# A change to a kernel

A Trainium2 kernel in raw Bass. Each change is traced through the code before it is run; then its result is given, and at the end why.

## The inputs

From the reference program:

~~~python
D_MODEL = 1024
BATCH = 1
SEQ = 512
DEPTH = 1
DEC_BATCH = 1
DEC_SEQ = 1024
PAST_LEN = 128
N_MEM = 256
GRID_W = 64
HEAD_DIM = 64
D_MIX = D_MODEL
D_SGU = D_MIX // 2
SGU_HEADS = D_SGU // HEAD_DIM
D_NA = D_MIX - D_SGU
NA_HEADS = D_NA // HEAD_DIM
D_IN = 2 * D_SGU + 3 * D_NA
CHUNK = 128
NA_KH_MAX = 8
NA_KW = 16
NA_QCOLS = 16
NA_KCOLS = 2 * NA_KW
N_COL_BLOCKS = GRID_W // NA_QCOLS
XA_HEADS = 4
XA_HEAD_DIM = 128
D_XA = XA_HEADS * XA_HEAD_DIM
N_GROUPS = 4
EXPERTS_PER_GROUP = 8
N_EXPERTS = N_GROUPS * EXPERTS_PER_GROUP
TOP_K_IN_GROUP = 2
D_EXPERT = 128
EPS = 1e-6
kernel_name = 'hymba_gmlp_natten_hmoe_encoder'
_drawn_inputs = setup_inputs
def setup_inputs(seed: int = 0) -> dict:
    key = jax.random.key(seed)
    ks = jax.random.split(key, 32)
    nrm = lambda k, shape, s: jax.random.normal(k, shape, jnp.float32) * s
    gain = lambda k, shape: 1.0 + 0.02 * jax.random.normal(k, shape, jnp.float32)
    L = DEPTH
    return {
        'x_prompt': nrm(ks[0], (BATCH, SEQ, D_MODEL), 1.0),
        'x_sample': nrm(ks[1], (DEC_BATCH, DEC_SEQ, D_MODEL), 1.0),
        'mem_prompt': nrm(ks[2], (BATCH, N_MEM, D_MODEL), 1.0),
        'mem_sample': nrm(ks[3], (DEC_BATCH, N_MEM, D_MODEL), 1.0),
        'g_mix': gain(ks[4], (L, D_MODEL)),
        'w_in': nrm(ks[5], (L, D_MODEL, D_IN), D_MODEL ** -0.5),
        'g_sgu_v': gain(ks[6], (L, D_SGU)),
        'sgu_w': nrm(ks[7], (L, SGU_HEADS, CHUNK, CHUNK), CHUNK ** -0.5),
        'sgu_b': 1.0 + nrm(ks[8], (L, SGU_HEADS, CHUNK), 0.02),
        'na_rpb': nrm(ks[9], (L, NA_HEADS, 2 * NA_KH_MAX - 1, 2 * NA_KW - 1), 0.1),
        'g_out_a': gain(ks[10], (L, D_SGU)),
        'g_out_b': gain(ks[11], (L, D_NA)),
        'w_out': nrm(ks[12], (L, D_MIX, D_MODEL), D_MIX ** -0.5),
        'g_xattn': gain(ks[13], (L, D_MODEL)),
        'g_mem': gain(ks[14], (L, D_MODEL)),
        'w_xq': nrm(ks[15], (L, D_MODEL, D_XA), D_MODEL ** -0.5),
        'w_xkv': nrm(ks[16], (L, D_MODEL, 2 * D_XA), D_MODEL ** -0.5),
        'w_xo': nrm(ks[17], (L, D_XA, D_MODEL), D_XA ** -0.5),
        'g_moe': gain(ks[18], (L, D_MODEL)),
        'w_router_group': nrm(ks[19], (L, D_MODEL, N_GROUPS), D_MODEL ** -0.5),
        'w_router_expert': nrm(ks[20], (L, D_MODEL, N_EXPERTS), D_MODEL ** -0.5),
        'w_exp_gate': nrm(ks[21], (L, N_EXPERTS, D_MODEL, D_EXPERT), D_MODEL ** -0.5),
        'w_exp_up': nrm(ks[22], (L, N_EXPERTS, D_MODEL, D_EXPERT), D_MODEL ** -0.5),
        'w_exp_down': nrm(ks[23], (L, N_EXPERTS, D_EXPERT, D_MODEL), D_EXPERT ** -0.5),
        'g_final': gain(ks[24], (D_MODEL,)),
    }
def setup_inputs(seed=0):
    import zlib
    import numpy as np
    out = dict(_drawn_inputs(seed))
    spreads = {}
    factors = {'g_sgu_v': 3.302,
     'sgu_b': 3.382,
     'g_out_a': 2.897,
     'g_out_b': 2.825,
     'g_xattn': 8.0,
     'g_mem': 5.429,
     'g_final': 8.114,
     'g_moe': 8.0}
    for name, (base, spread) in spreads.items():
        noise = np.random.default_rng([zlib.crc32(name.encode()), seed]).standard_normal(out[name].shape)
        drawn = base * np.exp(spread * noise) if base else spread * noise
        out[name] = __import__('jax').numpy.asarray(drawn.astype(out[name].dtype))
    for name, factor in factors.items():
        out[name] = (out[name] * factor).astype(out[name].dtype)
    return out
~~~

## The kernel

This version passes the check below. Parts that the changes do not touch are left out, as marked.

~~~python
import concourse.bass as bass
from concourse import mybir
from contextlib import ExitStack
F32 = mybir.dt.float32
F32R = mybir.dt.float32r
I32 = mybir.dt.int32
ALU = mybir.AluOpType
ACT = mybir.ActivationFunctionType
AX = mybir.AxisListType.X
P = 128
D = 1024
KT = D // P
SEQ_P, SEQ_S = 512, 1024
T = SEQ_P + SEQ_S
NT = T // P
CH = 512
NCH = T // CH
N_MEM = 256
HALF = 512
NH = 8
HD = 64
NPAIR = NH // 2
GW = 64
KC = 32
QC = 16
QROWS = 4
GTOK = QROWS * GW
NKG = T // GTOK
KREL = 12
XH = 4
NG, EPG = 4, 8
NE = NG * EPG
FE = 128
# ... lines 34 to 40 left out
NOVER = (2 * T + NE * (P - 1)) // P - NE
NOVER += 4 - NOVER % 4
NBLK = NE + NOVER
RING = 8
def hymba_encoder(nc, a, y_prompt, y_sample):
    ctx = ExitStack()
    with ctx:
# ... lines 48 to 52 left out
        def at(kb, *shape, dt=F32):
            used[0] += 1
            base = nc.sbuf_base + (-nc.sbuf_base) % 32
            return nc.alloc_sbuf_tensor_at(f"at_{kb}_{used[0]}".replace(".", "_"), [P, *shape], dt, offset=base + int(kb * 1024))[:]
        bank = [ctx.enter_context(nc.psum_tensor(f"bank{i}", [P, 512], F32)) for i in range(8)]
        def dram(name, shape, dt=F32):
            return nc.dram_tensor(name, shape, dt, kind="Internal").ap()
        y_mix = dram("y_mix", [T, 2 * HALF])
# ... lines 61 to 63 left out
        y_exp = dram("y_exp", [NBLK * P, D])
# ... lines 65 to 99 left out
        qk = at(144, NH, T)
        vals = at(0, NKG * 4, HALF)
        q_diag = [at(132 + 2 * j, 4, 2, QROWS, QC) for j in range(2)]
        na_o = [at(136 + j, 4, HD) for j in range(2)]
        na_p = [at(138 + 3 * j, 2, KREL * KC) for j in range(2)]
        na_pT = [at(194 + 3 * j, 2, KREL * KC) for j in range(2)]
        H = at(0, NT, D)
        w_out = [at(48 + 16 * n, KT, HALF) for n in range(2)]
        w_out_hi = [at(kb, KT, HALF, dt=F32R) for kb in (80, 128)]
        w_out_lo = [at(48 + 16 * n, KT, HALF, dt=F32R) for n in range(2)]
        y_cat = [at(96 + 4 * j, D) for j in range(2)]
        x_res = [at(104 + 4 * j, D) for j in range(2)]
# ... lines 112 to 121 stand in the diff
        w_xq = at(80, KT, HALF)
        w_xo = at(144, XH, D)
        w_xo_hi = at(176, XH, D, dt=F32R)
        w_xo_lo = at(144, XH, D, dt=F32R)
        h_T = at(48, KT, CH)
        q_x = [at(160, XH, CH), at(96 + 24, XH, CH)]
        p_x = [at(72 + 2 * n, 2, N_MEM) for n in range(4)]
        pT_x = at(96, XH, 2, CH)
        o_hi, o_lo = at(64, XH, CH, dt=F32R), at(112, XH, CH, dt=F32R)
        r_T = [at(168 + 4 * j, KT, P) for j in range(2)]
        w_rt = at(202, KT, NG + NE)
        logit = at(203.25, NT, NG + NE)
# ... lines 134 to 137 left out
        zeros = at(206.5, 256)
# ... lines 139 to 153 left out
        before = at(184.25, P)
# ... lines 155 to 178 left out
        vals_here = [sem(f"vals_here_{n}") for n in range(NKG // 2)]
        v_stored, ya_stored = pair("v_stored"), pair("ya_stored")
        na_stored = pair("na_stored")
        const_made, ident_made, fill_made, bias_neg = (sem(n) for n in ("const_made", "ident_made", "fill_made", "bias_neg"))
# ... lines 183 to 190 left out
        hi_made, lo_made = sem("hi_made"), sem("lo_made")
        diag_zero, diag_ready, s_done, s_biased, s_min, p_exp, s_rcp = (
            sem(n) for n in ("diag_zero", "diag_ready", "s_done", "s_biased", "s_min", "p_exp", "s_rcp"))
        pt_done, pt_evac_s, pt_evac_v, o_done, o_evac = (
            sem(n) for n in ("pt_done", "pt_evac_s", "pt_evac_v", "o_done", "o_evac"))
        w_out_here, w_xkv_here, w_xq_here, w_xo_here, w_rt_here = (sem(n) for n in ("w_out_here", "w_xkv_here", "w_xq_here", "w_xo_here", "w_rt_here"))
        y_here, xr_here = pair("y_here"), pair("xr_here")
        yb_ready, yt_done = pair("yb_ready"), pair("yt_done")
        yT_evac, wo_done, h_added = sem("yT_evac"), sem("wo_done"), pair("h_added")
        mem_here = pair("mem_here")
        n_sq, n_eps, n_rs, n_ready, nt_done, nt_evac = (sem(n) for n in ("n_sq", "n_eps", "n_rs", "n_ready", "nt_done", "nt_evac"))
# ... lines 202 to 205 left out
        route, route_exp, exp_done, chosen, route_const, count_done, slot_ready = (
            sem(n) for n in ("route", "route_exp", "exp_done", "chosen", "route_const", "count_done", "slot_ready"))
# ... lines 208 to 213 left out
        y_sent, all_sent, unused_filled = pair("y_sent"), sem("all_sent"), sem("unused_filled")
        f_add, f_out = sem("f_add"), sem("f_out")
        yg_here, out_sent = pair("yg_here"), pair("out_sent")
        TPC = CH // P
        norms = [("mem", n) for n in range(4)] + [("h", t) for t in range(NT)] + [("moe", t) for t in range(NT)]
        groups = []
        stages = []
        def mm(*group):
            stages.append(("mm", len(groups)))
            groups.append(group)
        def T_of(*norm):
            stages.append(("T", norms.index(norm)))
        def interleave(*lists):
            longest = max(len(calls) for calls in lists)
            for n in range(longest):
                for calls in lists:
                    for m in range(n * len(calls) // longest, (n + 1) * len(calls) // longest):
                        calls[m][0](*calls[m][1:])
        def routing_of(tiles):
            calls = [(T_of, "moe", tiles[0])]
            for t, nxt in zip(tiles, tiles[1:]):
                calls += [(mm, "route", t), (T_of, "moe", nxt)]
            return calls + [(mm, "route", tiles[-1])]
        def S(n):
            stages.append(("S", n))
        def PT(n):
            stages.append(("PT", n))
        for n in range(4):
            T_of("mem", n)
        interleave([(mm, "k_mem", h) for h in range(XH)] + [(mm, "v_mem", n) for n in range(4)],
                   [(T_of, "h", n) for n in range(TPC)])
# ... lines 245 to 286 stand in the diff
            sq_at[n] = place["T", n - 2] + 1
        for n in range(1, len(norms)):
            pre_at[n] = place["T", n - 1]
        for n, (kind, t) in enumerate(norms):
            if kind == "moe":
                after = place["mm", groups.index(("xo", t, 1))] + 1
# ... lines 293 to 296 left out
        for k, st in enumerate(stages):
            order += [("sq", n) for n in range(len(norms)) if sq_at[n] == k]
# ... lines 299 to 324 left out
        NSTEP = 2 * NKG
        def na_steps():
            return [(2 * g + n, g, (2 * n, 2 * n + 1)) for g in range(NKG) for n in range(2)]
        def is_first(i, j):
            return isinstance(i, int) and i == 0 and j == 0
        W_UVV_PLACE = {1: 0, 0: 2, 2: 3}
        def split_x(t):
            return 1 if isinstance(t, int) and t == 0 else 3 + t
        def split_xT(n):
            return 3 + NT + (0 if n == 0 else n + 1)
        def split_w_qk(i, j):
            if is_first(i, j):
# ... lines 337 to 346 stand in the diff
            nc.scalar.activation(hi, x, ACT.Copy).then_inc(hi_made, 1)
        def make_lo(dve, place, lo, x, hi):
            dve.wait_ge(hi_made, place + 1)
            nc.vector.tensor_tensor(lo, x, hi.bitcast(F32), ALU.subtract).then_inc(lo_made, 1)
        def split_products(out, terms):
            for k, (w_hi, w_lo, x_hi, x_lo) in enumerate(terms):
# ... lines 353 to 356 left out
        def first_then_loop(eng, n, body):
            body(0)
            with eng.Fori(1, n) as i:
                body(i)
        def tiles(eng, body, pairs=NT // 2):
# ... lines 362 to 377 left out
        def _(sp):
# ... lines 379 to 382 left out
            sp.dma_start(w_uvv[1], w_in[:, :, HALF:2 * HALF]).then_inc(w_in_here[1], 16)
# ... lines 384 to 391 left out
            sp.dma_start(w_uvv[0], w_in[:, :, 0:HALF]).then_inc(w_in_here[0], 16)
            sp.dma_start(w_uvv[2], w_in[:, :, 4 * HALF:5 * HALF]).then_inc(w_in_here[2], 16)
            rpb = a["na_rpb"][0]
            sp.wait_ge(fill_made, 1)
            sp.dma_start(pad_t[0:NH * 15, 39:55], rpb.rearrange("h r c -> (h r) c")[:, 7:23]).then_inc(pad_here, 16)
            sp.wait_ge(pad_here, 16)
            sp.dma_start(rpb_pad, pad_t[0:NH * 15, :]).then_inc(pad_here, 16)
            sp.wait_ge(pad_here, 32)
            sp.wait_ge(fill_made, 2)
            pad = rpb_pad.rearrange("(h r) c -> h r c", r=15)
            spread = 0
            for qc in range(QC):
                dst = bias_src[qc:P:QC]
# ... lines 405 to 415 left out
            def channel_tiles(i):
                for j in range(2):
                    sp.wait_ge(qk_done[j], i)
                    sp.dma_start(w_qk[j], w_in[:, :, bass.ds(2 * HALF + (2 * i + j) * P, P)]).then_inc(w_qk_here[j], 16)
            def spread_bias(h):
                for qr in range(QROWS):
                    p0 = (h % 2) * HD + qr * QC
                    src = bias_src[h * QC:(h + 1) * QC]
                    sp.dma_start(na_bias[p0:p0 + QC, h // 2], src[:, :, 3 - qr:15 - qr]).then_inc(bias_here, 16)
                    sp.dma_start(na_bias_row[p0:p0 + QC, h // 2, :, qr:qr + 8], src[:, :, 3:11]).then_inc(bias_here, 16)
            sp.wait_ge(att_done, NT)
            channel_tiles(0)
            sp.wait_ge(bias_neg, 2)
            for h in range(NH // 2):
                spread_bias(h)
            channel_tiles(1)
            for h in range(NH // 2, NH):
# ... lines 433 to 442 stand in the diff
            for g in range(NKG):
# ... lines 444 to 477 stand in the diff
                for j in range(2):
# ... lines 479 to 487 stand in the diff
                one = slice(e, e + 1) if isinstance(e, int) else bass.ds(e, 1)
                sp.dma_start(w_gu[n][:, 0], a["w_exp_gate"][0, one].rearrange("e (k p) f -> p (e k) f", p=P)).then_inc(w_e_here[n], 16)
                sp.dma_start(w_gu[n][:, 1], a["w_exp_up"][0, one].rearrange("e (k p) f -> p (e k) f", p=P)).then_inc(w_e_here[n], 16)
# ... lines 491 to 496 stand in the diff
                sp.wait_ge(n_ready, n + 1)
                sp.dma_start(xn_moe[t * P:(t + 1) * P], hs[n % 2]).then_inc(xn_stored[n % 2], 16)
                if t == TPC - 1:
                    sp.wait_ge(mm_done, n_groups["q", NCH - 1, XH - 1] + 1)
# ... lines 501 to 505 left out
            with sp.Fori(0, NE // RING - 1) as r:
# ... lines 507 to 514 left out
            for t in range(NT):
# ... lines 516 to 519 left out
                for n in range(2):
                    sp.dma_start(y[2 * (t % 2) + n], out_st[t % 2][n * HD:(n + 1) * HD]).then_inc(out_sent[t % 2], 16)
# ... lines 522 to 525 left out
        def _(pool):
# ... lines 527 to 541 left out
            def load_x(rows, i, j):
                pool.wait_ge(xt_done[j], i)
                pool.dma_start(x_in[j], rows).then_inc(x_here[j], 16)
# ... lines 545 to 576 left out
            def head_pair(hp):
                for g in range(NKG):
                    pool.wait_ge(s_done, 2 * (NSTEP * hp + max(2 * g - 2, 0)))
                    for half in range(2):
                        rows = slice(half * HD, (half + 1) * HD)
                        q = qk[rows, hp, g * GTOK:(g + 1) * GTOK].rearrange("p (r n c) -> p n r c", n=4, c=QC)
                        pool.tensor_copy(q_diag[g % 2][rows, :, half], q).then_inc(diag_ready, 1)
# ... lines 584 to 632 left out
        def _(act):
# ... lines 634 to 659 left out
            def tile_work(i, j, last):
# ... lines 661 to 680 left out
                act.dma_start(v_att[bass.ds(t * P, P)], v_st[j]).then_inc(v_stored[j], 16)
# ... lines 682 to 689 left out
                for r in range(2):
                    dst = y_mix[bass.ds(i * GTOK, GTOK), 0:HALF].rearrange("(n r c) d -> n r c d", n=4, r=QROWS)
                    act.dma_start(dst[:, 2 * j + r], y_an[j][r * GW:(r + 1) * GW]).then_inc(ya_stored[j], 16)
# ... lines 693 to 697 left out
            for j in range(2):
                act.wait_ge(ya_stored[j], 16 * 2 * NT // 2)
# ... lines 700 to 710 left out
            def head_pair(hp):
                base = NSTEP * hp
                def exps(s):
                    width = len(NA_GROUPS[s // 2][0]) * P
                    act.wait_ge(s_min, base + s + 1)
                    for n in range(2):
                        p = na_p[s % 2][:, n, 0:width]
                        nc.scalar.activation(p, p, ACT.Exp, bias=na_st[:, 2 * (s % 2) + n:2 * (s % 2) + n + 1], scale=-1.0,
                                             accum_out=na_st[:, 4 + 2 * (s % 2) + n:5 + 2 * (s % 2) + n]).then_inc(p_exp, 1)
                def evac_pT(s):
                    width = len(NA_GROUPS[s // 2][0]) * P
                    act.wait_ge(pt_done, base + s + 1)
                    act.wait_ge(o_done, base + s - 1 if s >= 1 else base)
                    nc.scalar.activation(na_pT[s % 2][:, 0, 0:width], bank[4][:, 0:width], ACT.Copy).then_inc(pt_evac_s, 1)
                for s in range(NSTEP + 1):
                    if s < NSTEP:
# ... lines 727 to 737 stand in the diff
                nc.scalar.activation(yb_junk, y_cat[j][:, HALF:], ACT.Square, scale=HALF ** -0.5,
                                     accum_out=ms[:, j:j + 1]).then_inc(x_sq[j], 1)
            def split_y_tile(i, j):
                t = 2 * i + j
                act.wait_ge(yT_evac, 2 * (t + 1))
# ... lines 743 to 751 stand in the diff
                if not last:
                    split_y_tile(*((i, 1) if j == 0 else (i + 1, 0)))
# ... lines 754 to 764 stand in the diff
                    eng.wait_ge(mm_evac, n_groups["xo", t, 1] + 1)
            act.wait_ge(x_sq[1], NT)
            for what, n in order:
                if what == "sq":
                    wait_source(act, n)
                    if n >= 2:
                        act.wait_ge(nt_done, n - 1)
                    stored = (n - n_norms["moe", 0]) // 2
                    if stored > 0:
                        act.wait_ge(xn_stored[n % 2], 16 * stored)
                    nc.scalar.activation(hs[n % 2], source(n), ACT.Square, scale=D ** -0.5,
# ... lines 776 to 792 left out
                elif what == "PT":
                    c, t, hp = n // 8, (n % 8) // 2, n % 2
                    act.wait_ge(ptx_done, n + 1)
                    if n % 8 == 0 and c > 0:
                        act.wait_ge(mm_done, n_groups["o", c - 1, XH - 1] + 1)
# ... lines 798 to 803 left out
            def expert(b, half, n, r):
# ... lines 805 to 807 left out
                act.wait_ge(y_sent[n % 2], 16 * half)
                nc.scalar.activation(y_st[n % 2][:, 0:HALF], bank[5][:], ACT.Copy).then_inc(y_evac_s, 1)
                act.wait_ge(y_evac_s, b + 1)
                act.wait_ge(y_evac_v, b + 1)
                act.dma_start(y_exp[bass.ds(b * P, P)], y_st[n % 2]).then_inc(y_sent[n % 2], 16)
            expert_blocks(act, expert)
            act.wait_ge(table_ready, 1)
            act.wait_ge(unused_filled, 16 * NOVER)
            overflow_blocks(act, expert)
            used = act.value_load(over_n[0:1, 0:1], min_val=0, max_val=NOVER)
            act.wait_ge(y_sent[0], 16 * (NE // 2) + 16 * ((used + 1) // 2))
            act.wait_ge(y_sent[1], 16 * (NE // 2) + 16 * (used // 2))
# ... lines 820 to 828 left out
        def _(dve):
            nc.vector.memset(pad_t, MASKED).then_inc(fill_made, 1)
            nc.vector.memset(bias_src, MASKED).then_inc(fill_made, 1)
            nc.vector.memset(zeros, 0.0).then_inc(fill_made, 1)
# ... lines 833 to 861 left out
            def tile_work(i, j, last):
# ... lines 863 to 876 left out
                nc.vector.tensor_tensor(mixed.rearrange("p (h d) -> p h d", h=NH), bank[5][:].rearrange("p (h d) -> p h d", h=NH),
                                        sgu_b.unsqueeze(2).to_broadcast([P, NH, HD]), ALU.add).then_inc(mix_bias, 1)
# ... lines 879 to 883 left out
                dve.wait_ge(ya_stored[j], 32 * i)
# ... lines 885 to 889 left out
            for j in range(2):
                dve.wait_ge(ya_stored[j], 16 * 2 * NT // 2)
# ... lines 892 to 903 left out
            dve.wait_ge(bias_here, 16 * 3 * QC + 16 * 2 * NH * QROWS)
            def head_pair(hp):
                base = NSTEP * hp
                def scores(s):
                    keys, first, row_masked = NA_GROUPS[s // 2]
                    width = len(keys) * P
                    kind = s % 2
                    bias = (na_bias_row if row_masked else na_bias)[:, hp, kind:kind + 2, first:first + width // KC]
                    for n in range(2):
                        dve.wait_ge(s_done, 2 * (base + s) + n + 1)
                        if n == 0:
                            dve.wait_ge(pt_done, base + s - 1 if s >= 1 else base)
                        nc.vector.scalar_tensor_tensor(
                            na_p[s % 2][:, n, 0:width].rearrange("p (r c) -> p r c", c=KC),
                            bank[2 * (s % 2) + n][:, 0:width].rearrange("p (r c) -> p r c", c=KC), -NA_SCALE,
                            bias[:, n], ALU.mult, ALU.add).then_inc(s_biased, 1)
                    dve.wait_ge(s_biased, 2 * (base + s + 1))
                    nc.vector.tensor_reduce(na_st[:, 2 * (s % 2):2 * (s % 2) + 2], na_p[s % 2][:, :, 0:width], AX, ALU.min).then_inc(s_min, 1)
                def evac_pT(s):
                    width = len(NA_GROUPS[s // 2][0]) * P
                    dve.wait_ge(p_exp, 2 * (base + s + 1))
                    dve.wait_ge(o_evac, 2 * (base + s - 1) if s >= 1 else 2 * base)
                    nc.vector.reciprocal(na_st[:, 8 + 2 * (s % 2):10 + 2 * (s % 2)], na_st[:, 4 + 2 * (s % 2):6 + 2 * (s % 2)]).then_inc(s_rcp, 1)
                    dve.wait_ge(pt_done, base + s + 1)
                    dve.wait_ge(o_done, base + s - 1 if s >= 1 else base)
                    nc.vector.tensor_copy(na_pT[s % 2][:, 1, 0:width], bank[5][:, 0:width]).then_inc(pt_evac_v, 1)
                def evac_o(s):
                    g = s // 2
                    dve.wait_ge(o_done, base + s + 1)
                    dve.wait_ge(s_rcp, base + s + 1)
                    if s % 2 == 0:
                        dve.wait_ge(na_stored[g % 2], 32 * (3 * hp + g // 2))
                    for half in range(2):
                        rows = slice(half * HD, (half + 1) * HD)
                        o = bank[6 + s % 2][rows, 0:2 * P].rearrange("p (n d) -> p n d", n=2)[:, :, half * HD:(half + 1) * HD]
                        r = na_st[rows, 8 + 2 * (s % 2):10 + 2 * (s % 2)].unsqueeze(2).to_broadcast([HD, 2, HD])
                        nc.vector.tensor_tensor(na_o[g % 2][rows, 2 * (s % 2):2 * (s % 2) + 2], o, r, ALU.mult).then_inc(o_evac, 1)
                for s in range(NSTEP + 2):
                    if s < NSTEP:
                        scores(s)
                    if 1 <= s <= NSTEP:
# ... lines 945 to 954 stand in the diff
            def gain_evac(dst, n, gain, done):
                g = gain[:, 4 * n:4 * n + 4].unsqueeze(2).to_broadcast([P, 4, P])
                nc.vector.tensor_tensor(dst, bank[n][:].rearrange("p (k t) -> p k t", k=4), g, ALU.mult).then_inc(done, 1)
            def evac_yT(i, j):
                dve.wait_ge(yt_done[j], i + 1)
                if not is_first(i, j):
                    dve.wait_ge(wo_done, 2 * i + j - 1)
                for n in range(2):
                    gain_evac(y_T[j][:, 4 * n:4 * n + 4], n, g_out, yT_evac)
            def split_y_tile(i, j):
# ... lines 965 to 973 stand in the diff
                    evac_yT(*nxt)
                    split_y_tile(*nxt)
                if not last_pair:
                    scale_y(i + 1, j)
                t = 2 * i + j
                dve.wait_ge(wo_done, t + 1)
                dve.wait_ge(xr_here[j], 32 * (i + 1))
                for n in range(2):
                    cols = slice(n * HALF, (n + 1) * HALF)
                    nc.vector.tensor_tensor(H[:, t, cols], bank[2 + 2 * j + n][:], x_res[j][:, cols], ALU.add).then_inc(h_added[j], 1)
            out_tiles(dve, add_rows)
# ... lines 985 to 991 stand in the diff
                    dve.wait_ge(nt_done, n + 1)
                    if kind == "mem":
                        dst, gain = mem_T[:, :, t * P:(t + 1) * P], g_mem
                    elif kind == "h":
                        if t % TPC == 0 and t > 0:
                            dve.wait_ge(mm_done, n_groups["q", t // TPC - 1, XH - 1] + 1)
                        dst, gain = h_T[:, :, (t % TPC) * P:(t % TPC + 1) * P], g_xattn
                    else:
                        if t >= 2:
                            dve.wait_ge(mm_done, n_groups["route", t - 2] + 1)
                        dst, gain = r_T[t % 2], g_moe
                    for b in range(2):
                        gain_evac(dst[:, 4 * b:4 * b + 4], b, gain, nt_evac)
                elif what == "mm":
# ... lines 1006 to 1008 left out
                    if kind == "xo":
                        t, half = which
                        cols = slice(half * HALF, (half + 1) * HALF)
                        nc.vector.tensor_tensor(H[:, t, cols], H[:, t, cols], b[:], ALU.add).then_inc(mm_evac, 1)
# ... lines 1013 to 1016 left out
                    elif kind == "route":
                        nc.vector.tensor_copy(logit[:, which[0]], b[:, 0:NG + NE]).then_inc(mm_evac, 1)
                    else:
                        dst = {"k_mem": lambda: k_mem[:, which[0]], "v_mem": lambda: v_mem[:, which[0]],
                               "q": lambda: q_x[which[0] % 2][:, which[1]]}[kind]()
                        nc.vector.tensor_copy(dst, b[:]).then_inc(mm_evac, 1)
# ... lines 1023 to 1040 left out
            def step(ins):
                done[0] += 1
                ins.then_inc(route, 1)
                dve.wait_ge(route, done[0])
# ... lines 1045 to 1155 left out
        def _(pe):
# ... lines 1157 to 1178 left out
            def tile_work(i, j, last):
# ... lines 1180 to 1192 left out
                if first:
                    pe.wait_ge(lo_made, W_UVV_PLACE[2] + 1)
# ... lines 1195 to 1200 left out
                for h in range(NH):
                    mm = nc.tensor.matmul(bank[5][:, h * HD:(h + 1) * HD], sgu_wT[:, h], v_n[:, h * HD:(h + 1) * HD],
                                          start=True, stop=True)
                mm.then_inc(mix_done, 1)
# ... lines 1205 to 1207 left out
            def channel_tiles(i):
                for j in range(2):
                    pe.wait_ge(lo_made, split_w_qk(i, j) + 1)
                    pe.wait_ge(qk_evac_v[j], 2 * i)
                    pe.wait_ge(qk_evac_s[j], i)
                    for n in range(NCH):
                        c = slice(n * CH, (n + 1) * CH)
                        if is_first(i, j):
                            pe.wait_ge(lo_made, split_xT(n) + 1)
# ... lines 1217 to 1220 left out
            for j in range(2):
                pe.wait_ge(qk_evac_v[j], NH)
                pe.wait_ge(qk_evac_s[j], NH // 2)
            def head_pair(hp):
                base = NSTEP * hp
                def scores(s):
                    g = s // 2
                    keys = NA_GROUPS[g][0]
                    if s % 2 == 0:
                        pe.wait_ge(diag_ready, 2 * (NKG * hp + g + 1))
                    pe.wait_ge(s_biased, 2 * (base + s) - 2 if s >= 1 else 2 * base)
                    for n in range(2):
                        block = 2 * (s % 2) + n
                        q = q_diag[g % 2][:, block].rearrange("p h r c -> p (h r c)")
                        row0 = keys[0] * QROWS
                        k = qk[:, NPAIR + hp].rearrange("p (r c) -> p r c", c=GW)
                        k = k[:, row0:row0 + QROWS * len(keys), COL_START[block]:COL_START[block] + KC]
                        nc.tensor.matmul(bank[2 * (s % 2) + n][:, 0:P * len(keys)], q, k, start=True, stop=True).then_inc(s_done, 1)
                def transpose_p(s):
                    nk = len(NA_GROUPS[s // 2][0])
                    pe.wait_ge(p_exp, 2 * (base + s + 1))
                    pe.wait_ge(pt_evac_s, base + s)
                    pe.wait_ge(pt_evac_v, base + s)
                    for n in range(2):
                        for k in range(nk):
                            last = nc.tensor.transpose(bank[4 + n][:, k * P:(k + 1) * P], na_p[s % 2][:, n, k * P:(k + 1) * P], ident)
                    last.then_inc(pt_done, 1)
                def values(s):
                    keys = NA_GROUPS[s // 2][0]
                    pe.wait_ge(pt_evac_s, base + s + 1)
                    pe.wait_ge(pt_evac_v, base + s + 1)
                    pe.wait_ge(vals_here[keys[-1] // 2], 16 * 4 * 2)
                    pe.wait_ge(vals_here[keys[0] // 2], 16 * 4 * 2)
                    pe.wait_ge(o_evac, 2 * (base + s - 1) if s >= 1 else 2 * base)
                    for n in range(2):
                        for k, kg in enumerate(keys):
                            last = nc.tensor.matmul(bank[6 + s % 2][:, n * P:(n + 1) * P], na_pT[s % 2][:, n, k * P:(k + 1) * P],
                                                    vals[:, 4 * kg + 2 * (s % 2) + n, bass.ds(hp * P, P)],
                                                    start=(k == 0), stop=(k == len(keys) - 1))
                    last.then_inc(o_done, 1)
                for s in range(NSTEP + 2):
                    if s < NSTEP:
                        scores(s)
                    if 1 <= s <= NSTEP:
                        transpose_p(s - 1)
# ... lines 1266 to 1273 stand in the diff
                for k in range(KT):
                    last = nc.tensor.transpose(bank[k // 4][:, (k % 4) * P:(k % 4 + 1) * P], y_cat[j][:, k * P:(k + 1) * P], ident)
                last.then_inc(yt_done[j], 1)
            transpose_y(0, 0)
            def out_tile(i, j, last):
                if j == 0:
                    transpose_y(i, 1)
                elif not last:
                    transpose_y(i + 1, 0)
                t = 2 * i + j
# ... lines 1284 to 1289 stand in the diff
            tiles(pe, out_tile)
            for j in range(2):
                pe.wait_ge(h_added[j], NT)
            for what, n in stages:
                if what == "T":
                    pe.wait_ge(n_ready, n + 1)
                    pe.wait_ge(nt_evac, 2 * n)
                    for k in range(KT):
                        last = nc.tensor.transpose(bank[k // 4][:, (k % 4) * P:(k % 4 + 1) * P], hs[n % 2][:, k * P:(k + 1) * P], ident)
                    last.then_inc(nt_done, 1)
                elif what == "mm":
# ... lines 1301 to 1312 left out
                    elif kind == "q":
                        c, h = which
                        pe.wait_ge(w_xq_here, 16)
                        pe.wait_ge(nt_evac, 2 * (n_norms["h", TPC * c + TPC - 1] + 1))
# ... lines 1317 to 1322 left out
                    elif kind == "xo":
                        t, half = which
                        pe.wait_ge(lo_made, SPLIT_W_XO + 1)
                        pe.wait_ge(mm_evac, n_groups["o", t // TPC, XH - 1] + 1)
                        rows, cols = slice(t % TPC * P, (t % TPC + 1) * P), slice(half * HALF, (half + 1) * HALF)
                        split_products(b[:], [(o_hi[:, h, rows], o_lo[:, h, rows], w_xo_hi[:, h, cols], w_xo_lo[:, h, cols])
                                              for h in range(XH)]).then_inc(mm_done, 1)
                        continue
                    else:
                        t = which[0]
                        pe.wait_ge(w_rt_here, 32)
                        pe.wait_ge(nt_evac, 2 * (n_norms["moe", t] + 1))
                        b = b[:, 0:NG + NE]
                        steps = [(r_T[t % 2][:, k], w_rt[:, k]) for k in range(KT)]
                    for k, (w, x) in enumerate(steps):
                        mm = nc.tensor.matmul(b if kind == "route" else b[:], w, x, start=(k == 0), stop=(k == len(steps) - 1))
                    mm.then_inc(mm_done, 1)
                elif what == "S":
                    c, t, hp = n // 8, (n % 8) // 2, n % 2
                    seq = 0 if c * CH < SEQ_P else 1
                    pe.wait_ge(mm_evac, n_groups["q", c, XH - 1] + 1)
                    if n >= 2:
                        pe.wait_ge(px_exp, 2 * (n - 1))
                    for h in (2 * hp, 2 * hp + 1):
                        mm = nc.tensor.matmul(bank[6 + n % 2][:, (h % 2) * N_MEM:(h % 2 + 1) * N_MEM],
                                              q_x[c % 2][:, h, t * P:(t + 1) * P], k_mem[:, h, seq * N_MEM:(seq + 1) * N_MEM],
                                              start=True, stop=True)
                    mm.then_inc(sx_done, 1)
# ... lines 1351 to 1378 left out
            def expert(b, half, n, r):
                pe.wait_ge(xgt_evac, 2 * (b + 1))
                pe.wait_ge(w_e_here[n], 48 * (r + 1))
                for k in range(KT):
                    mm = nc.tensor.matmul(bank[2][:, 0:2 * FE], x_gT[n % 2][:, k], w_gu[n][:, :, k], start=(k == 0), stop=(k == KT - 1))
# ... lines 1384 to 1390 left out
                for k in range(2):
                    mm = nc.tensor.matmul(bank[5 + k][:], act_T[n % 2], w_dn[n][:, k * HALF:(k + 1) * HALF], start=True, stop=True)
# ... lines 1393 to 1414 left out
~~~

## The check

Each version is built for the chip and then run in the instruction-level simulator with its race detector on. The run must end, and the outputs must be finite and agree with the reference within bounds. A version can fail by a data race, a semaphore race, a deadlock, NaN or inf, wrong values, a read of memory that it has not written, or a refusal by the build. The simulator fills memory that was never written with NaN and refuses most reads of bytes that still belong to an earlier tile. The race detector takes semaphore waits and drains, with what follows from them, as order. Queue order serves between TensorE's matmuls and transposes, except in the row-tile case below; on another engine it does not order a compute instruction's write after an earlier compute instruction's read, whatever the distance. It also counts as data races, when nothing orders them, two engines on one PSUM bank and 32-partition quadrant, reads included; two matmuls from different row tiles of one tiling mode into one bank and quadrant; and two Pool instructions in which different Q7 cores both read or both write the same 16 partitions, the cores being counted from each operand's start partition. A wait on an engine's compute instruction covers its earlier compute instructions. Most reads of SBUF or PSUM bytes last written under another tensor's name are refused, padding included.

## Change 1, to the kernel above

~~~diff
--- before.py
+++ after.py
@@ -112,10 +112,10 @@
         y_T = [at(112 + 4 * j, KT, P) for j in range(2)]
         y_hi = [at(176 + 4 * j, KT, P, dt=F32R) for j in range(2)]
         y_lo = [at(112 + 4 * j, KT, P, dt=F32R) for j in range(2)]
-        yb_junk = at(198, HALF)
-        mem_in = [at(120 + 4 * j, D) for j in range(2)]
+        yb_junk = at(200, HALF)
+        mem_in = [at(kb, D) for kb in (120, 124, 184, 188)]
         w_xkv = at(144, KT, D)
-        mem_T = at(176, KT, 4 * P)
+        mem_T = at(64, KT, 4 * P)
         k_mem = at(128, XH, 4 * P)
         v_mem = at(136, 4, HALF)
         hs = [at(194 + 4 * j, D) for j in range(2)]
@@ -245,42 +245,31 @@
         for h in range(XH):
             mm("q", 0, h)
         interleave([(S, n) for n in range(4)], [(T_of, "h", TPC + n) for n in range(TPC)])
+        def xo_of(c):
+            return [(mm, "xo", TPC * c + t, half) for t in range(TPC) for half in range(2)]
         for c in range(NCH):
-            if c > 0:
-                for n in range(4):
-                    S(8 * c + n)
-            softmax = []
+            softmax = [] if c == 0 else [(S, 8 * c + n) for n in range(4)]
             for n in range(8):
                 softmax.append((PT, 8 * c + n))
                 if n < 4:
                     softmax.append((S, 8 * c + 4 + n))
-            if c + 1 < NCH:
-                interleave(softmax, [(mm, "q", c + 1, h) for h in range(XH)])
+            if c == 0:
+                interleave(softmax, [(mm, "q", 1, h) for h in range(XH)])
+            elif c + 1 < NCH:
+                interleave(softmax, xo_of(c - 1), [(T_of, "h", TPC * (c + 1) + n) for n in range(TPC)]
+                           + [(mm, "q", c + 1, h) for h in range(XH)])
             else:
-                interleave(softmax, routing_of(range(TPC, 2 * TPC)))
+                interleave(softmax, xo_of(c - 1), routing_of(range(TPC)))
             for h in range(XH):
                 mm("o", c, h)
-            xo = [(mm, "xo", TPC * c + t, half) for t in range(TPC) for half in range(2)]
-            if c == 0:
-                interleave(xo, [(T_of, "h", 2 * TPC + n) for n in range(TPC)])
-            elif c + 1 < NCH:
-                interleave(xo, routing_of(range(TPC)))
-            else:
-                for call in xo[:3]:
-                    call[0](*call[1:])
-                last = 2 * TPC
-                T_of("moe", last)
-                for n, call in enumerate(xo[3:]):
-                    call[0](*call[1:])
-                    if n == 1:
-                        mm("route", last)
-                        T_of("moe", last + 1)
-                    elif n == 3:
-                        mm("route", last + 1)
-                        T_of("moe", last + 2)
-                mm("route", last + 2)
-                T_of("moe", last + 3)
-                mm("route", last + 3)
+        xo, last = xo_of(NCH - 1), 2 * TPC
+        interleave(xo, routing_of(range(TPC, 2 * TPC)) + [(T_of, "moe", last), (mm, "route", last)])
+        T_of("moe", last + 1)
+        mm("route", last + 1)
+        T_of("moe", last + 2)
+        mm("route", last + 2)
+        T_of("moe", last + 3)
+        mm("route", last + 3)
         place = {st: n for n, st in enumerate(stages)}
         sq_at, pre_at = {0: 0, 1: 0}, {0: 0}
         for n in range(2, len(norms)):
@@ -337,10 +326,10 @@
                 return split_xT(0) + 1
             return 3 + NT + NCH + 2 * i + j
         def split_w_out(n):
-            return 3 + NT + NCH + NH + n
+            return 3 + NT + NCH + NH + 2 * n
         def split_y(t):
-            return 3 + NT + NCH + NH + 2 + t
-        SPLIT_W_XO = split_y(NT)
+            return 3 + NT + NCH + NH + (1 if isinstance(t, int) and t == 0 else 2 + t)
+        SPLIT_W_XO = split_y(NT - 1) + 1
         def split_o(c, h):
             return SPLIT_W_XO + 1 + XH * c + h
         def make_hi(act, place, hi, x):
@@ -433,10 +422,6 @@
                 spread_bias(h)
             with sp.Fori(2, NH // 2) as i:
                 channel_tiles(i)
-            sp.wait_ge(fill_made, 3)
-            for b in range(NE, NBLK):
-                sp.dma_start(y_exp[b * P:(b + 1) * P].rearrange("p (a c) -> p a c", c=256),
-                             zeros.unsqueeze(1).to_broadcast([P, D // 256, 256])).then_inc(unused_filled, 16)
             for j in range(2):
                 sp.wait_ge(v_stored[j], 16 * NT // 2)
                 sp.wait_ge(qk_done[j], NH // 2)
@@ -444,34 +429,50 @@
                 rows = v_att[g * GTOK:(g + 1) * GTOK].rearrange("(r c) n -> r c n", c=GW)
                 for n in range(4):
                     sp.dma_start(vals[:, 4 * g + n], rows[:, COL_START[n]:COL_START[n] + KC]).then_inc(vals_here[g // 2], 16)
-            for n in range(2):
-                cols = a["w_out"][0][:, n * HALF:(n + 1) * HALF]
-                sp.dma_start(w_out[n], cols.rearrange("(k p) n -> p k n", p=P)).then_inc(w_out_here, 16)
+            def store_group(hp, g):
+                sp.wait_ge(o_evac, 4 * (NKG * hp + g + 1))
+                for half in range(2):
+                    dst = y_mix[g * GTOK:(g + 1) * GTOK, bass.ds(HALF + (2 * hp + half) * HD, HD)]
+                    sp.dma_start(dst.rearrange("(n q) d -> q n d", n=4),
+                                 na_o[g % 2][half * HD:(half + 1) * HD]).then_inc(na_stored[g % 2], 16)
             def head_pair(hp):
                 for g in range(NKG):
-                    sp.wait_ge(o_evac, 4 * (NKG * hp + g + 1))
-                    for half in range(2):
-                        dst = y_mix[g * GTOK:(g + 1) * GTOK, bass.ds(HALF + (2 * hp + half) * HD, HD)]
-                        sp.dma_start(dst.rearrange("(n q) d -> q n d", n=4),
-                                     na_o[g % 2][half * HD:(half + 1) * HD]).then_inc(na_stored[g % 2], 16)
-            first_then_loop(sp, NPAIR, head_pair)
-            for j in range(2):
-                sp.wait_ge(na_stored[j], 16 * 2 * NPAIR * NKG // 2)
-                sp.wait_ge(ya_stored[j], 16 * 2 * NT // 2)
+                    store_group(hp, g)
+            def load_w_out(part):
+                n, k = part // KT, part % KT
+                sp.dma_start(w_out[n][:, k], a["w_out"][0][k * P:(k + 1) * P, n * HALF:(n + 1) * HALF]).then_inc(w_out_here, 16)
+            for g in range(NKG):
+                store_group(0, g)
+                for part in range(3 * g, min(3 * g + 3, 2 * KT)):
+                    load_w_out(part)
+            with sp.Fori(1, NPAIR - 1) as hp:
+                head_pair(hp)
+            for g in range(NKG - 1):
+                store_group(NPAIR - 1, g)
             def load_rows(i, j, x_rows):
-                sp.wait_ge(yt_done[j], i)
+                if not (isinstance(i, int) and i == 0):
+                    sp.wait_ge(yt_done[j], i)
                 sp.dma_start(y_cat[j], y_mix[bass.ds((2 * i + j) * P, P)]).then_inc(y_here[j], 16)
-                sp.wait_ge(h_added[j], 2 * i)
+                if not (isinstance(i, int) and i == 0):
+                    sp.wait_ge(h_added[j], 2 * i)
                 x_rows = x_rows.rearrange("(r n c) d -> n r c d", n=4, c=QC)
                 for n in range(2):
                     sp.dma_start(x_res[j][n * HD:(n + 1) * HD], x_rows[2 * j + n]).then_inc(xr_here[j], 16)
             for j in range(2):
+                sp.wait_ge(ya_stored[j], 16 * 2 * NT // 2)
+            sp.wait_ge(na_stored[0], 32 * (3 * (NPAIR - 1) + 1))
+            sp.wait_ge(s_biased, 2 * NPAIR * NSTEP)
+            for j in range(2):
                 load_rows(0, j, a["x_prompt"][0][0:GTOK])
+            store_group(NPAIR - 1, NKG - 1)
+            for j in range(2):
+                sp.wait_ge(na_stored[j], 16 * 2 * NPAIR * NKG // 2)
             sp.dma_start(w_xkv, a["w_xkv"][0].rearrange("(k p) n -> p k n", p=P)).then_inc(w_xkv_here, 16)
             sp.dma_start(w_rt[:, :, 0:NG], a["w_router_group"][0].rearrange("(k p) n -> p k n", p=P)).then_inc(w_rt_here, 16)
             sp.dma_start(w_rt[:, :, NG:], a["w_router_expert"][0].rearrange("(k p) n -> p k n", p=P)).then_inc(w_rt_here, 16)
-            for j in range(2):
-                sp.dma_start(mem_in[j], a["mem_prompt"][0][j * P:(j + 1) * P]).then_inc(mem_here[j], 16)
+            for n, rows in enumerate((a["mem_prompt"][0], a["mem_sample"][0])):
+                for j in range(2):
+                    sp.dma_start(mem_in[2 * n + j], rows[j * P:(j + 1) * P]).then_inc(mem_here[j], 16)
             for j in range(2):
                 load_rows(1, j, a["x_prompt"][0][GTOK:2 * GTOK])
             with sp.Fori(2, NT // 2) as i:
@@ -479,9 +480,6 @@
                     load_rows(i, j, a["x_sample"][0][bass.ds(i * GTOK - SEQ_P, GTOK)])
             sp.wait_ge(wo_done, NT)
             sp.dma_start(w_xq, a["w_xq"][0].rearrange("(k p) n -> p k n", p=P)).then_inc(w_xq_here, 16)
-            for j in range(2):
-                sp.wait_ge(n_ready, j + 1)
-                sp.dma_start(mem_in[j], a["mem_sample"][0][j * P:(j + 1) * P]).then_inc(mem_here[j], 16)
             def load_expert(e, n, used):
                 if used is not None:
                     sp.wait_ge(y_done, used)
@@ -491,6 +489,10 @@
                 sp.dma_start(w_dn[n], a["w_exp_down"][0, one].rearrange("e p d -> (e p) d")).then_inc(w_e_here[n], 16)
             sp.wait_ge(mm_done, 2 * XH)
             sp.dma_start(w_xo, a["w_xo"][0].rearrange("(k p) n -> p k n", p=P)).then_inc(w_xo_here, 16)
+            sp.wait_ge(fill_made, 3)
+            for b in range(NE, NBLK):
+                sp.dma_start(y_exp[b * P:(b + 1) * P].rearrange("p (a c) -> p a c", c=256),
+                             zeros.unsqueeze(1).to_broadcast([P, D // 256, 256])).then_inc(unused_filled, 16)
             first_moe = n_norms["moe", 0]
             for n in range(first_moe, len(norms)):
                 t = norms[n][1]
@@ -727,11 +729,7 @@
                         exps(s)
                     if s >= 1:
                         evac_pT(s - 1)
-            head_pair(0)
-            act.wait_ge(w_out_here, 32)
-            make_hi(act, split_w_out(0), w_out_hi[0], w_out[0])
-            with act.Fori(1, NPAIR) as hp:
-                head_pair(hp)
+            first_then_loop(act, NPAIR, head_pair)
             def square_y(i, j):
                 act.wait_ge(y_here[j], 16 * (i + 1))
                 act.wait_ge(x_sq[1 - j], NT // 2 + i + j)
@@ -743,9 +741,13 @@
                 make_hi(act, split_y(t), y_hi[j], y_T[j])
             for j in range(2):
                 square_y(0, j)
+            act.wait_ge(w_out_here, 16 * 2 * KT)
+            make_hi(act, split_w_out(0), w_out_hi[0], w_out[0])
+            split_y_tile(0, 0)
             act.wait_ge(pt_done, NPAIR * NSTEP)
+            for j in range(2):
+                act.wait_ge(na_stored[j], 16 * 2 * NPAIR * NKG // 2)
             make_hi(act, split_w_out(1), w_out_hi[1], w_out[1])
-            split_y_tile(0, 0)
             def out_tile(i, j, last, last_pair):
                 if not last_pair:
                     square_y(i + 1, j)
@@ -754,11 +756,11 @@
             out_tiles(act, out_tile)
             def source(n):
                 kind, t = norms[n]
-                return mem_in[n % 2] if kind == "mem" else H[:, t]
+                return mem_in[n] if kind == "mem" else H[:, t]
             def wait_source(eng, n):
                 kind, t = norms[n]
                 if kind == "mem":
-                    eng.wait_ge(mem_here[n % 2], 16 * (n // 2 + 1))
+                    eng.wait_ge(mem_here[n % 2], 32)
                 elif kind == "h":
                     eng.wait_ge(h_added[t % 2], 2 * (t // 2 + 1))
                 else:
@@ -945,10 +947,7 @@
                         evac_pT(s - 1)
                     if s >= 2:
                         evac_o(s - 2)
-            head_pair(0)
-            make_lo(dve, split_w_out(0), w_out_lo[0], w_out[0], w_out_hi[0])
-            with dve.Fori(1, NPAIR) as hp:
-                head_pair(hp)
+            first_then_loop(dve, NPAIR, head_pair)
             def scale_y(i, j):
                 dve.wait_ge(x_rs[j], NT // 2 + i + 1)
                 nc.vector.tensor_scalar(y_cat[j][:, HALF:], y_cat[j][:, HALF:], rs[:, j:j + 1], None, ALU.mult).then_inc(yb_ready[j], 1)
@@ -965,9 +964,10 @@
                 make_lo(dve, split_y(2 * i + j), y_lo[j], y_T[j], y_hi[j])
             for j in range(2):
                 scale_y(0, j)
+            make_lo(dve, split_w_out(0), w_out_lo[0], w_out[0], w_out_hi[0])
             evac_yT(0, 0)
+            split_y_tile(0, 0)
             make_lo(dve, split_w_out(1), w_out_lo[1], w_out[1], w_out_hi[1])
-            split_y_tile(0, 0)
             def add_rows(i, j, last, last_pair):
                 if not last:
                     nxt = (i, 1) if j == 0 else (i + 1, 0)
@@ -985,7 +985,7 @@
             for what, n in order:
                 if what == "pre":
                     dve.wait_ge(n_rs, n + 1)
-                    src = mem_in[n % 2] if norms[n][0] == "mem" else H[:, norms[n][1]]
+                    src = mem_in[n] if norms[n][0] == "mem" else H[:, norms[n][1]]
                     nc.vector.tensor_scalar(hs[n % 2], src, rs[:, 4 + n % 2:5 + n % 2], None, ALU.mult).then_inc(n_ready, 1)
                 elif what == "T":
                     kind, t = norms[n]
@@ -1266,8 +1266,7 @@
                     if s >= 2:
                         values(s - 2)
             first_then_loop(pe, NPAIR, head_pair)
-            for j in range(2):
-                pe.wait_ge(na_stored[j], 16 * 2 * NPAIR * NKG // 2)
+            pe.wait_ge(o_evac, 2 * NPAIR * NSTEP)
             def transpose_y(i, j):
                 pe.wait_ge(yb_ready[j], i + 1)
                 pe.wait_ge(yT_evac, 2 * (2 * i + j))
@@ -1284,6 +1283,8 @@
                 pe.wait_ge(lo_made, split_y(t) + 1)
                 pe.wait_ge(h_added[j], 2 * i)
                 for n in range(2):
+                    if n == 1 and is_first(i, j):
+                        pe.wait_ge(lo_made, split_w_out(1) + 1)
                     mm = split_products(bank[2 + 2 * j + n][:], [(y_hi[j][:, k], y_lo[j][:, k], w_out_hi[n][:, k], w_out_lo[n][:, k])
                                                                  for k in range(KT)])
                 mm.then_inc(wo_done, 1)
~~~

### Trace

1. Hunks in order.
- Layout: `yb_junk` 198→200 KiB; `mem_in` becomes four tiles at 120, 124, 184, 188; `mem_T` 176→64.
- Stage list: `xo(c-1)` now runs beside chunk c's softmax; routing moves later.
- Split numbering: `split_w_out`, `split_y`, `SPLIT_W_XO`.
- SP: the `y_exp` zero fill moves after the `w_xo` load; `w_out` arrives in 16 parts; `store_group` is split out; the first row loads go before the last store; all memory rows load at once.
- ACT and DVE: the `w_out[0]` splits move after the head pairs; `mem_here` wait becomes 32.
- PE: `na_stored` wait becomes `o_evac`; a new `lo_made` wait for the second half.

2. Layout during attention. `qk` fills 144-192 (8*1536*4 B), `na_pT` 194-200, `na_p` 138-144, `na_o` 136-138, `q_diag` 132-136. `yb_junk` at 198 would have met `na_pT[1]` (197-200); at 200-202 it does not. It still lies inside `hs[1]` (198-202), which is written only after `act.wait_ge(x_sq[1], NT)`. The unprinted layout lines could hold a small tensor at 200-202; no printed line does.

3. `mem_T` 64-80 lies over `w_out_lo[1]`. Can DVE overwrite weights still being multiplied? Every `add_rows` has `dve.wait_ge(wo_done, t + 1)`, so t=11 gives 12 before the norm stages. Closed. It also lies over `p_x` (72-80) and `o_hi` (64-72). The k_mem and v_mem groups precede S(0) in `stages`; ACT's exp must read S's product from PE, whose completion covers earlier matmuls. `o_hi` comes from an "o" group, later still. `h_T` ends at 64.

4. `mem_in[2]`, `mem_in[3]` at 184-192 replace bytes of `qk`. The loads follow `sp.wait_ge(na_stored[j], 384)`; the last store waited for `o_evac` 96, and DVE's `o_done`, PE's score matmuls and Pool's `diag_ready` stand behind it. Later `w_xo_hi` (176-192) covers the tiles, but its source load follows `mm_done >= 8`. In the new list the first eight groups are still the four k_mem and four v_mem, so all memory norms are finished. `mem_in[0:2]` under `q_x[1]` (120-128): DVE has passed `nt_done` waits since reading them. Semaphore: each `mem_here[j]` gets two DMAs, 32 in all, and the wait is for 32, so no partial count serves.

5. Stages. c=0: softmax with q(1), then o(0). c=1: S8-15, PT8-15 with xo(0), T h8-11, q(2), then o(1). c=2: softmax with xo(1) and moe 0-3, then o(2). The tail holds xo(2), moe 4-7, moe 8, then 9-11. Can o(c) overwrite the single `o_hi/o_lo` before xo(c-1) reads it? Both operands are written from o(c)'s product, and o(c) follows all xo(c-1) on PE. The single `pT_x`: `act.wait_ge(mm_done, n_groups["o", c - 1, XH - 1] + 1)` at n=8, 16. `q_x[0]` for q(2): S0-7 ended in c=0. `h_T` for h8: DVE waits for q(1).

6. Tail order by hand: lists of 8 and 10. Index n issues xo call n*8//10: none at 0, t8 halves at 1 and 2, t9 at 3 and 4, none at 5, t10 at 6 and 7, t11 at 8 and 9. T moe8 is at 8, so xo(8,1) precedes it; moe 9 to 11 come after all. The `"moe"` branch places squares after xo(t,1), so each is available before its T. Norm T order stays ascending: h8-11, then moe 0-11. The SP wait for q(2) at t=3 follows that store, and q(2) depends on nothing later. Closed.

7. Split counts, B = 3+NT+NCH+NH. ACT issues `w_out[0]`, y0, `w_out[1]`, y1. Numbers: B, B+1, B+2, B+3 (2+t with t=1). t=11 is B+13, and `SPLIT_W_XO` is B+14, as before. DVE issues lo in that same order. PE waits B+2 for t=0 and, at n=1, B+3. Should the hidden `tiles` pass a register for t=0, the result is B+3, which waits longer and needs only lines that precede. No cycle: ACT's y0 needs `yT_evac` 2, which needs DVE's lo of `w_out[0]`, whose hi was issued earlier; ACT's `w_out[1]` needs only SP's last store.

8. Early row load. Does `na_stored[0] >= 32*(3*3+1) = 320` really prove group 0 of pair 3? Groups 2 and 4 also increment it. Yet SP issues store (3,2) only after its `o_evac`, and DVE wrote that `na_o` after `dve.wait_ge(na_stored[g % 2], 32 * (3 * hp + g // 2))` = 320, when only group 0 was outstanding. Store (3,4) likewise stands behind 352. So the SP wait is already met in order, and no other increment can stand in. Rows 0-255 of `y_mix` are complete; groups 4 and 5 write rows 1024 up. `ya_stored` 192 covers the left half.

9. The load writes `y_cat` 96-104 and `x_res` 104-112 while attention drains. The bias tables' addresses are left out; their sole printed attention reader is `scores`, and `s_biased` 2*4*12 = 96 ends it. Deadlock? s=11's `scores` needs `pt_done` and evacuations whose stores (3,0) to (3,3) SP has issued; store (3,4) needs `o_evac` 92, given at s=11 in the same DVE pass. Store 5 then needs 96. Fine.

10. `w_out_hi[1]` (128-144) covers `q_diag`, `na_o` and `na_p`: ACT waits `pt_done` 48 and both `na_stored` at 384, so PE and the store DMAs are done. `y_T[0]` at 112 is written after DVE's own `s_biased` wait. `y_hi[0]` (176) overlies `qk`: `yT_evac` follows PE's transposes.

11. PE's `o_evac` 96: banks 0-3 were last read by DVE scores, which those evacuations cover; banks 4 and 5 by `pt_evac_s` and `pt_evac_v`, waited in `values`. `y_cat` data reach PE through `y_here`, `x_sq`, the scale and `yb_ready`. Closed by that chain.

12. `w_out` parts: g gives 3,3,3,3,3,1 = 16, times 16 = 256 = `16 * 2 * KT`. The region was already loaded before attention, so its later load meets no older printed user. ACT waits for all before hi.

13. Zero fill: `zeros` at 206.5-207.5 must survive until after `w_xo`. `logit` ends near 204.9 (12*36*4 B) and no printed tile covers it; lines 134 to 153 are unseen. ACT still waits `unused_filled` 16*NOVER before overflow writes to `y_exp`.

14. Weighing: no printed line leaves an access unordered or a wait unmet. The riskiest new access is the early load of `y_mix` rows under the last stores, closed by DVE's 320 wait and `s_biased` 96. The unseen residue is the neighbours of `yb_junk` and `zeros` and the expert ring loads. The forecast is a pass.

Verdict before the run: it passes the check (chance of passing: 77 in 100).

### Result

The version passed the check.

## Why change 1 passed

A near version failed with a data race:

~~~text
RaceCondition: Single-core race (core 0)
WRITE(at_128_60_108) without proper synchronization with prior op READ(at_137_51_99) that updates na_stored_1 to 368, but this WRITE only waited on na_stored_1 >= 352. The prior op is SDMA packets on HWDGE queue of SP (qSPDynamicHW) engines 0,1,2,3,4,5,6,7,8,9,10,11,12,13,14,15 (#212 on engine 0).
Prior Instruction I-608 :  SP DMACopy wait:S[o_evac]>=96 out=[dt.float32@y_mix_set+1311616:[[1024, 64], [65536, 4], [1, 64]]] in=[dt.float32@at_137_51_99_set:[[256, 64], [64, 4], [1, 64]]] queue=qSPDynamicHW mode=Copy oob_is_err=True cce_op=AluOpType.bypass single_packet=False ant_dge_precooked=False  update:S[na_stored_1]+=16
[cut]
~~~

From that version to this one (the hunks that bear on the fault; 5 others are left out):

~~~diff
--- before.py
+++ after.py
@@ -739,9 +742,11 @@
             for j in range(2):
                 square_y(0, j)
-            act.wait_ge(w_out_here, 32)
+            act.wait_ge(w_out_here, 16 * 2 * KT)
             make_hi(act, split_w_out(0), w_out_hi[0], w_out[0])
+            split_y_tile(0, 0)
             act.wait_ge(pt_done, NPAIR * NSTEP)
+            for j in range(2):
+                act.wait_ge(na_stored[j], 16 * 2 * NPAIR * NKG // 2)
             make_hi(act, split_w_out(1), w_out_hi[1], w_out[1])
-            split_y_tile(0, 0)
             def out_tile(i, j, last, last_pair):
                 if not last_pair:
~~~

The easiest break was `make_hi(act, split_w_out(1), w_out_hi[1], w_out[1])`. `w_out_hi[1]` fills 128 to 144 KiB, and `na_o[1]` lies inside it at 137. The early `load_rows(0, j, ...)` takes away an old protection: `y_here` used to follow SP's waits for all stores, but it now precedes `store_group(NPAIR - 1, NKG - 1)`.

Between its two `w_out` splits the near version's ACT held only `act.wait_ge(pt_done, NPAIR * NSTEP)`. PE's transposes being done says nothing about the last store's DMA. The message names the pair: the write of `at_128_60_108`, against I-608, which reads `at_137_51_99` and waits for `o_evac` 96. Its offset 1311616 is row 1280, column 896: group 5, head pair 3, half 0, taking `na_stored_1` to 368. The write was covered only to 352. The one printed wait at 352 on `na_stored[1]` is DVE's in `evac_o` for that group, and ACT's write does not follow that wait.

The passing version adds `act.wait_ge(na_stored[j], 16 * 2 * NPAIR * NKG // 2)`, 384, which both halves must supply. The deciding rule is in the DMA skill page: the full semaphore count says the transfer is finished. The detector's message applies it.

On a chip. No chip run of this version is shown, and a pass in the simulator leaves that open.

The trace in hindsight. The forecast was right, and step 10 decided it: it names `w_out_hi[1]` over `q_diag`, `na_o` and `na_p` and closes it with both `na_stored` waits at 384, the wait that the near version lacked. Step 14 gave the early row load as the riskiest access; that one also holds, by 320 and `s_biased` 96. Recounted: the split numbers B to B+3 and B+14, the tail interleave, 16 parts making 256, and `o_evac` 92 and 96. Steps 2, 9 and 13 rested on left-out layout lines; the pass settles for the simulator that nothing live lay under `yb_junk`, the early `y_cat` and `x_res` loads, or `zeros`.

To carry over. When a load is moved ahead of the last store, list every later write that relied on that load's semaphore to prove the store had finished, and check that each is still ordered after the store, for example by a wait for the store's own full count.
